# A change to a kernel

A Trainium2 kernel in raw Bass. Each change is traced through the code before it is run; then its result is given, and at the end why.

## The inputs

From the reference program:

~~~python
D_MODEL = 2048
BATCH = 1
SEQ = 512
DEPTH = 1
MIX_W = D_MODEL
ATT_W = MIX_W // 2
HEAD_DIM = 128
N_ATT_HEADS = ATT_W // HEAD_DIM
CONV_W = MIX_W // 4
CONV_TAPS = 3
POOL_W = MIX_W - ATT_W - CONV_W
POOL_WINDOWS = (2, 4, 8, 16)
POOL_GROUP = POOL_W // len(POOL_WINDOWS)
Q_BLOCK = 128
LN_EPS = 1e-5
DEEPNORM_ALPHA = (2 * DEPTH) ** 0.25
DEEPNORM_BETA = (8 * DEPTH) ** -0.25
IN_WIDTHS = (ATT_W, ATT_W, ATT_W, ATT_W, N_ATT_HEADS,
             CONV_W, CONV_W, CONV_W, CONV_W, POOL_W, POOL_W)
IN_W = sum(IN_WIDTHS)
IN_SPLITS = tuple(sum(IN_WIDTHS[:i + 1]) for i in range(len(IN_WIDTHS) - 1))
CHUNK = 64
D_MIX = D_MODEL
ATTN_WIDTH = D_MIX // 2
SSD_WIDTH = D_MIX - ATTN_WIDTH
ATTN_HEAD_DIM = 128
ATTN_Q_HEADS = ATTN_WIDTH // ATTN_HEAD_DIM
ATTN_KV_HEADS = 2
ROPE_THETA = 500000.0
ROPE_PARTIAL_DIV = 4
IDX_HEADS = 16
IDX_HEAD_DIM = 64
IDX_TOPK_MAX = 256
SSD_HEAD_DIM = 64
SSD_HEADS = SSD_WIDTH // SSD_HEAD_DIM
SSD_GROUPS = 4
SSD_STATE = 128
SSD_CONV = 4
def setup_inputs(seed=0):
    out = dict(first_inputs(seed))
    for name, value in second_inputs(seed + 1).items():
        if name != "x":
            out[name + "_2"] = value
    return out
def setup_inputs(seed=0):
    import zlib
    import numpy as np
    out = dict(_drawn_inputs(seed))
    spreads = {}
    factors = {'pool_scale': 4.027, 'conv_b_2': 8.0, 'd_skip_2': 2.692, 'ln_b_2': 5.569}
    for name, (base, spread) in spreads.items():
        noise = np.random.default_rng([zlib.crc32(name.encode()), seed]).standard_normal(out[name].shape)
        drawn = base * np.exp(spread * noise) if base else spread * noise
        out[name] = __import__('jax').numpy.asarray(drawn.astype(out[name].dtype))
    for name, factor in factors.items():
        out[name] = (out[name] * factor).astype(out[name].dtype)
    return out
~~~

## The kernel

This version passes the check below. Parts that the changes do not touch are left out, as marked.

~~~python
from contextlib import ExitStack, contextmanager
import concourse.bass as bass
from concourse import mybir
import numpy as np
P = 128
S = 512
D = 2048
QB = S // P
KT = D // P
UNIT = 1024
UK = UNIT // P
HEADS = 8
SSD_HEADS = 16
GROUPS = 4
# ... lines 15 to 26 left out
T_MISC = T_BACK1 + 16
T_SSD = T_MISC + 1
T_IDX = T_SSD + 6 * GROUPS
T_KV = T_IDX + 8
T_HEAD2 = T_KV + 4
# ... lines 32 to 40 stand in the diff
NPAR = 0
for _name, _n in (("b_f", 1), ("conv_w", 12), ("pool_scale", 4), ("conv_w2", 64), ("conv_b2", 16),
                  ("dt_bias", 1), ("a_log", 1), ("d_skip", 8), ("norm_w", 8), ("inv_count", 16), ("ln1_g", KT), ("ln1_b", KT)):
    PC[_name] = NPAR
    NPAR += _n
class Steps:
    def __init__(self, eng, sem):
        self.eng, self.sem, self.n, self.off = eng, sem, 0, 0
    def __call__(self, ins):
        ins.then_inc(self.sem, 1)
# ... lines 51 to 63 left out
def tile_at(first, n, i=0, per=0):
    return (first + n) // 2 + i * (per // 2), (first + n) % 2
BACK_ORDER = [list(range(12)) + [15, 14, 13, 12], list(range(4)) + list(range(8, 16)) + list(range(4, 8))]
EARLY = 4
def block_kernel(nc, x_t, x_rows, w_fg, stream, params, pool_w, ln1, ln2, rope_idx, rope_qk, out):
    fp32, fp32r = mybir.dt.float32, mybir.dt.float32r
    ACT, ALU, AX = mybir.ActivationFunctionType, mybir.AluOpType, mybir.AxisListType.X
    MULT, ADD, SUB, MIN, MAX = ALU.mult, ALU.add, ALU.subtract, ALU.min, ALU.max
    h_rows = nc.dram_tensor("h_rows", [S, D], fp32, kind="Internal").ap()
    decay_dram = nc.dram_tensor("decay_dram", [2 * SSD_HEADS, S], fp32, kind="Internal").ap()
    cum_dram = nc.dram_tensor("cum_dram", [HEADS, S], fp32, kind="Internal").ap()
    with ExitStack() as ctx:
        def sb(name, shape, dt=fp32):
            return ctx.enter_context(nc.sbuf_tensor(name, shape, dt))
        def sem(name):
            return ctx.enter_context(nc.semaphore(name))
# ... lines 80 to 89 stand in the diff
        gT = sb("gT", [P, S])
        gate = sb("gate", [P, S])
        tmp = sb("tmp", [P, S])
        padded = sb("padded", [P, 16 + S])
# ... lines 94 to 96 left out
        wide = sb("wide", [P, D])
        rope_q = sb("rope_q", [P, 2, S])
        ident = sb("ident", [P, P])
        upper = sb("upper", [P, P])
# ... lines 101 to 104 left out
        cumN = sb("cumN", [P, QB, 16])
        dtN = sb("dtN", [P, QB, 16])
        wN = sb("wN", [P, QB, 16])
        ecumN = sb("ecumN", [P, QB, 16])
        widxN = sb("widxN", [P, QB, 16])
# ... lines 110 to 113 left out
        stats = sb("stats", [P, QB, 4, 6])
        mv = sb("mv", [P, QB, 2])
        rstd = sb("rstd", [P, QB, 2])
# ... lines 117 to 122 stand in the diff
        gamma = probsT[:, :, :].rearrange("p a b -> p (a b)")
        beta = wide[:, :]
        gamma1 = [kT[:, 0, :], kT[:, 1, :], rope_q[:, 0, :], rope_q[:, 1, :]]
        beta1 = [vN[:, 0, :, :].rearrange("p j n -> p (j n)"), vN[:, 1, :, :].rearrange("p j n -> p (j n)"), qT, vT]
        xdt = wide[:, 0:1024].rearrange("p (c f) -> p c f", c=QB)
        states = wide[:, 1024:2048].rearrange("p (c f) -> p c f", c=QB)
# ... lines 129 to 140 stand in the diff
        Z = [[probsT[:, 0, :], probsT[:, 1, :]], [feats[:, 4, :], feats[:, 5, :]]]
        LB = [rope_q[:, 0, :], rope_q[:, 1, :], vN[:, 0, :, :].rearrange("p j n -> p (j n)"), gate[:, :]]
        EB = [probsT[:, 3, :], qT[:, :], kT[:, 0, :], kT[:, 1, :]]
        SQ = [tmp[:, :], probsT[:, 2, :]]
        QI = [probs[:, 0, :], probs[:, 1, :], probs[:, 2, :], probs[:, 3, :], probsT[:, 0, :], probsT[:, 1, :],
              feats[:, 0, :], feats[:, 1, :]]
        RELU = [[tmp, qT, vT], [gT, probsT[:, 2, :], probsT[:, 3, :]]]
        banks = [ctx.enter_context(nc.psum_tensor(f"bank{i}", [P, S], fp32)) for i in range(8)]
        ACC, B, O, M = banks[0:2], banks[2:6], banks[6], banks[7]
# ... lines 150 to 153 left out
        raw_loaded = [sem(f"raw_loaded{s}") for s in range(4)]
        hi_ready, lo_ready, unit_used = sem("hi_ready"), sem("lo_ready"), sem("unit_used")
        acc_taken = sem("acc_taken")
# ... lines 157 to 170 left out
        feat_done = sem("feat_done")
        v_turned, v_ready = sem("v_turned"), sem("v_ready")
        pool_in, pool_done = sem("pool_in"), sem("pool_done")
# ... lines 174 to 180 stand in the diff
        ln1_loaded = [sem(f"ln1_loaded{db}") for db in range(4)]
        decay_kept, decay_loaded = sem("decay_kept"), [sem(f"decay_loaded{r}") for r in range(4)]
        prep_turn, prep_turned = sem("prep_turn"), sem("prep_turned")
        prep_ready, decay_spread = sem("prep_ready"), sem("decay_spread")
        idx_roped, idx_scored, idx_summed = sem("idx_roped"), sem("idx_scored"), sem("idx_summed")
# ... lines 186 to 192 stand in the diff
        @block.sync
        def _(sp):
            def load(m, s):
                sp.dma_start(raw[:, s, :], stream[at(4 * m + s - 2), :, :].rearrange("u p n -> p (u n)"))\
                    .then_inc(raw_loaded[s], 16)
            def load_x(c):
                k0, k1 = X_CUTS[c]
                sp.dma_start(feats[:, k0:k1, :], x_t[:, k0:k1, :]).then_inc(x_loaded[c], 16)
# ... lines 201 to 214 left out
            def load_next(m, s):
                sp.wait_ge(lo_ready, 4 * m + s - 7)
                load(m, s)
            def load_decay(g, of, bufs):
                for r in range(4):
                    row = SSD_HEADS * of + 4 * g + r
                    sp.dma_start(bufs[r], decay_dram[row:row + 1, :].to_broadcast([P, S])).then_inc(decay_loaded[r], 16)
# ... lines 222 to 239 left out
            sp.wait_ge(rows_stored, STORED[1])
        @block.gpsimd
        def _(pool):
# ... lines 243 to 246 left out
            nc.gpsimd.memset(w_hi[:, 0:2, :].bitcast(fp32), 0.0).then_inc(fg_zeroed, 1)
# ... lines 248 to 252 left out
            select(upper[:, :], ALU.is_ge, 0.0, 0, [[1, P]], -1)
            step(nc.gpsimd.memset(last_row[:, :], 0.0))
            select(last_row[:, :], ALU.not_equal, 1.0, -(P - 1), [[0, P]], 1)
            step(nc.gpsimd.memset(padded[:, 0:16], 0.0))
            nc.gpsimd.memset(ones[:, :], 1.0).then_inc(consts, 1)
            def low_part(m, s):
                pool.wait_ge(hi_ready, 4 * m + s - 3)
                nc.gpsimd.tensor_sub(w_lo[:, s, :], raw[:, s, :], w_hi[:, s, :].bitcast(fp32)).then_inc(lo_ready, 1)
            def low_parts(start, end):
# ... lines 262 to 276 stand in the diff
                return nc.tensor.matmul(o, a, b, start=start, stop=stop)
            def turn(o, a):
                k = a.shape[0]
                return nc.tensor.transpose(o, a, ident[0:k, 0:k])
            def project_first():
                pe.wait_ge(first_ready, 2)
                for e in range(KT):
# ... lines 284 to 287 left out
                    hi, lo = w_hi[:, 2 + u, P * k:P * k + P], w_lo[:, 2 + u, P * k:P * k + P]
                    mm(M[:, :], fg_w[:, e, :], planes_hi[:, e, :], e == 0, False)
                    fg_last = mm(M[:, :], fg_w[:, e, :], planes_lo[:, e, :], False, e == KT - 1)
                    if k == UK - 1:
                        fg_last.then_inc(unit_used, 1)
                    mm(ACC[1][:, :], hi, planes_hi[:, e, :], e == 0, False)
                    mm(ACC[1][:, :], hi, planes_lo[:, e, :], False, False)
                    last = mm(ACC[1][:, :], lo, planes_hi[:, e, :], False, e == KT - 1)
                last.then_inc(unit_used, 2)
            def project(tile, acc_before, planes_cut=None, between=None):
                m, p = tile
                if acc_before is not None:
                    pe.wait_ge(acc_taken, acc_before)
                for u in range(2):
                    s = 2 * p + u
                    pe.wait_ge(lo_ready, 4 * m + s - 3)
                    for k in range(UK):
# ... lines 305 to 307 left out
                        hi, lo = w_hi[:, s, P * k:P * k + P], w_lo[:, s, P * k:P * k + P]
                        mm(ACC[p][:, :], hi, planes_hi[:, e, :], e == 0, False)
                        mm(ACC[p][:, :], hi, planes_lo[:, e, :], False, False)
                        last = mm(ACC[p][:, :], lo, planes_hi[:, e, :], False, e == KT - 1)
                    last.then_inc(unit_used, 1)
                    if u == 0 and between is not None:
                        between()
            def project_half(tile, half, acc_before=None):
                m, p = tile
                if acc_before is not None:
                    pe.wait_ge(acc_taken, acc_before)
                tokens = slice(256 * half, 256 * half + 256)
                for u in range(2):
                    s = 2 * p + u
                    if half == 0:
                        pe.wait_ge(lo_ready, 4 * m + s - 3)
                    for k in range(UK):
# ... lines 325 to 327 left out
                        hi, lo = w_hi[:, s, P * k:P * k + P], w_lo[:, s, P * k:P * k + P]
# ... lines 329 to 343 left out
            def head_pv(a, g, dst=O):
                pe.wait_ge(probsT_ready, a + 1)
                for j in range(QB):
                    last = mm(dst[:, P * j:S], vN[:, g, j, :], probsT[:, j, P * j:S], j == 0, j == QB - 1)
                last.then_inc(pv_done, 1)
            def turn_v(dst, src):
                for j in range(QB):
                    last = turn(dst[:, P * j:P * j + P], src[:, P * j:P * j + P])
                last.then_inc(v_turned, 1)
            def turn_head_v(h):
                pe.wait_ge(acc_taken, T_HEAD1 + 4 * h + 3)
                turn_v(M, vT)
            def attn_start1(a):
                pe.wait_ge(acc_taken, T_HEAD1 + 4 * a + 2)
# ... lines 358 to 364 left out
            def turn_cum():
                pe.wait_ge(cum_ready, 1)
                for i in range(QB):
                    last = turn(O[:, 8 * i:8 * i + 8], cumT[0:HEADS, P * i:P * i + P])
                last.then_inc(cum_turned, 1)
# ... lines 370 to 373 left out
            for h in range(1, HEADS):
                a = h - 1
                first = T_HEAD1 + 4 * h
# ... lines 377 to 395 left out
            def pool_window(g):
                pe.wait_ge(pool_in, 4 - g)
                mm(O[:, :], poolw[:, g, :], tmp[:, :]).then_inc(pool_done, 1)
            for n, g in enumerate((3, 2, 1, 0)):
                project(tile_at(T_POOL, 2 * n), T_POOL + 2 * n - 1)
# ... lines 401 to 417 stand in the diff
                            pe.wait_ge(lo_ready, 4 * m + s - 3)
                            for k in range(2):
                                n = 4 * q + 2 * u + k
# ... lines 421 to 441 stand in the diff
            def turn_rows(r):
                pe.wait_ge(rows_scaled, r + 1)
                pe.wait_ge(rest_scaled, r + 1)
                if r == 0:
                    pe.wait_ge(rows_taken, 12)
                if r == 2:
                    pe.wait_ge(rows_taken, 16)
                for b in range(4):
                    if r == 1:
                        pe.wait_ge(planes_ready, 32 + b + 1)
                    if r == 2 and b >= 2:
                        pe.wait_ge(planes_ready, 32 + 4 + b - 1)
                    if r == 3:
                        pe.wait_ge(planes_ready, 32 + 4 + b + 3)
                    for k in range(4):
# ... lines 457 to 463 stand in the diff
            turn_rows(2)
            project_half(tile_at(T_SSD, 0), 0)
            turn_rows(3)
            project_half(tile_at(T_MISC, 0), 1)
            project_half(tile_at(T_SSD, 0), 1)
            def prepare():
                pe.wait_ge(prep_turn, 5)
                srcs = [cumT[:, :]] + [bias[0:SSD_HEADS, k, :] for k in range(4)]
                for k, src in enumerate(srcs):
                    for i in range(QB):
                        c = 64 * k + 16 * i
                        last = turn(M[:, c:c + 16], src[:, P * i:P * i + P])
                last.then_inc(prep_turned, 1)
            def spread_decay():
                pe.wait_ge(prep_ready, 1)
                mm(O[:, 0:64], last_row[:, :], ecumN[:, :, :].rearrange("p c h -> p (c h)")).then_inc(decay_spread, 1)
            def idx_scores(t):
                pe.wait_ge(idx_roped, t + 1)
                for i in range(1, QB):
# ... lines 483 to 485 left out
                    for half in range(2):
                        lanes = slice(64 * half, 64 * half + 64)
                        if t == 0 and SCORES[half][i - 1] is M:
                            pe.wait_ge(ssd_exp, EXP_STEPS * (GROUPS - 1) + 5)
                        mm(SCORES[half][i - 1][:, 0:n], QI[t][lanes, P * i:n], k_idx[lanes, 0:n]).then_inc(idx_scored, 1)
            def ssd_tile(n):
                project(tile_at(T_SSD, n), T_SSD + n - SK - 1)
            def ssd_turn(g):
                xbc = XBC[g % 2]
                pe.wait_ge(silu_done, 4 * g + 4)
                for c in range(QB):
                    chunk = slice(P * c, P * c + P)
                    last = mm(B[0][:, chunk], xbc[:, 0, chunk], xbc[:, 1, chunk])
                last.then_inc(ssd_mm, 1)
                for src, dst in ((0, B[3]), (2, O), (3, M)):
                    if src == 3 and g:
                        pe.wait_ge(ssd_exp, EXP_STEPS * (g - 1) + 5)
                    for c in range(QB):
                        chunk = slice(P * c, P * c + P)
                        last = turn(dst[:, chunk], xbc[:, src, chunk])
                    last.then_inc(ssd_mm, 1)
            def ssd_states(g):
                pe.wait_ge(ssd_vec, VEC_STEPS * g + 3)
                for c in range(QB - 1):
                    dst = (B[3] if c < 2 else O)[:, 256 * (c % 2):256 * (c % 2) + 256]
                    last = mm(dst, vT[:, P * c:P * c + P], states[:, c, :])
                last.then_inc(ssd_mm, 1)
            def ssd_head(g, r):
                pe.wait_ge(ssd_vec, VEC_STEPS * g + 9 + r)
                lanes = slice(64 * (r % 2), 64 * (r % 2) + 64)
                dst, L, E = B[1 + r // 2], LB[r], EB[r]
# ... lines 517 to 562 left out
            pe.wait_ge(acc_taken, T_KV + 4 - SK)
# ... lines 564 to 581 left out
            pe.wait_ge(acc_taken, T_BACK2 - SK)
# ... lines 583 to 585 left out
        def _(act):
            step = Steps(act, act_steps)
            def signal(ins, s, value):
                ins.then_inc(s, 1)
                act.wait_ge(s, value)
            def round_first(u, value):
                act.wait_ge(raw_loaded[2 + u], 16)
                signal(nc.scalar.activation(w_hi[:, 2 + u, :], raw[:, 2 + u, :], ACT.Copy), first_hi, value)
# ... lines 594 to 605 stand in the diff
                signal(nc.scalar.activation(dst, ACC[p][:, :], func), acc_taken, count)
            def take_gate(tile, count):
                take(tile, gate[:, :], count, ACT.Silu)
# ... lines 609 to 617 left out
            def load_cum_row(a):
                act.dma_start(cum_rows, cum_dram[a:a + 1, :].to_broadcast([P, S])).then_inc(cum_loaded, 16)
            def cut_hi(k, value):
                signal(nc.scalar.activation(planes_hi[:, k, :], feats[:, k, :], ACT.Copy), plane_hi, value)
            def cut_early(blk, first):
                act.wait_ge(unit_used, 2 * first - 1)
                act.wait_ge(feat_done, 24 * blk + EARLY)
# ... lines 625 to 642 left out
            act.wait_ge(unit_used, 2)
# ... lines 644 to 708 left out
            def back_and_norm(blk, first, rows_in, after_cut):
                act.wait_ge(unit_used, 2 * first)
                act.wait_ge(feat_done, 16 * blk + 15)
                for n in range(EARLY, KT):
                    if n == KT - 1:
                        turn_round(tile_at(first, 0))
                        turn_round(tile_at(first, 1))
                        act.wait_ge(feat_done, 16 * (blk + 1))
# ... lines 717 to 719 left out
                def load_resid(db):
                    act.dma_start(resid[db % 2][:, :, :],
                                  rows_in[:, S * db:S * db + S].rearrange("(m p) d -> p m d", p=P))\
                        .then_inc(resid_loaded[db % 2], 16)
                if blk:
                    act.wait_ge(rows_stored, STORED[0])
                load_resid(0)
                load_resid(1)
                if blk:
                    for db in range(4):
                        cols = slice(S * db, S * db + S)
                        act.dma_start(gamma1[db][:, :], ln1[0:1, cols].to_broadcast([P, S])).then_inc(ln1_loaded[db], 16)
                        act.dma_start(beta1[db][:, :], ln1[1:2, cols].to_broadcast([P, S])).then_inc(ln1_loaded[db], 16)
                    act.dma_start(gamma, ln2[0:1, :].to_broadcast([P, D])).then_inc(ln_loaded, 16)
                    act.dma_start(beta, ln2[1:2, :].to_broadcast([P, D])).then_inc(ln_loaded, 16)
                for db in range(4):
# ... lines 736 to 744 stand in the diff
                    act.wait_ge(var_ready, n)
                    signal(nc.scalar.activation(rstd[:, r, 0:1], mv[:, r, 1:2], ACT.Sqrt, bias=EPS), root_ready, n)
                def scale_rows(r, part):
                    n = 4 * blk + r + 1
                    act.wait_ge(rstd_ready, n)
# ... lines 750 to 758 stand in the diff
                    for b in range(4):
                        n, bank = 4 * r + b + 1, TURNED[r][b]
                        if b < 2:
                            act.wait_ge(rows_turned, n)
                            for k in range(4):
                                cols, e = bank[:, P * k:P * k + P], 4 * b + k
                                ins = nc.scalar.activation(cols, cols, ACT.Identity,
# ... lines 766 to 773 left out
                def store_z(r):
                    act.wait_ge(rest_scaled, r + 1)
                    act.dma_start(h_rows[P * r:P * r + P, :], row(r)).then_inc(rows_stored, 16)
                if blk == 0:
# ... lines 778 to 784 left out
                    turn_round(tile_at(first, 14))
                    cut_turned(1)
                    turn_round(tile_at(first, 15))
                    root(3)
                    scale_rows(3, half_row(3, 0))
                    cut_turned(2)
                    cut_turned(3)
                    for r in range(QB):
                        store_z(r)
# ... lines 794 to 800 stand in the diff
            back_and_norm(0, T_BACK1, x_rows, {EARLY: lambda: turn_round(tile_at(T_POOL, 7))})
            SK = BACK_TILES
            act.wait_ge(planes_ready, 48)
            turn_round(tile_at(T_MISC, 0))
            take(tile_at(T_MISC, 0), gT[:, :], T_MISC - SK + 1)
            R = [bias[0:SSD_HEADS, k, :] for k in range(4)]
# ... lines 807 to 810 left out
            act.wait_ge(prep_turn, 3)
            step(nc.scalar.activation(R[1], R[1], ACT.Exp))
# ... lines 813 to 842 stand in the diff
            def ssd_root(g):
                act.wait_ge(ssd_mm, MM_STEPS * g + 10)
                n = EXP_STEPS * g + 5
                signal(nc.scalar.activation(gT[:, :], M[:, :], ACT.Ln, bias=EPS, scale=1.0 / 256), ssd_exp, n)
# ... lines 847 to 857 left out
            for it in range(GROUPS + 1):
                for k in range(6):
                    ssd_tile(it, k)
# ... lines 861 to 867 stand in the diff
            turn_round(t)
            act.dma_start(rope_q[:, :, :], rope_qk).then_inc(rope_q_loaded, 16)
            ssd_root(GROUPS - 1)
            act.wait_ge(feat_done, 16 + 2 * GROUPS)
            take(t, QI[6], T_IDX - SK + 7)
            t = tile_at(T_IDX, 7)
            turn_round(t)
            take(t, QI[7], T_IDX - SK + 8)
# ... lines 876 to 893 left out
            def head_tiles2(h):
# ... lines 895 to 907 left out
                act.wait_ge(feat_done, 16 + 2 * GROUPS + h)
# ... lines 909 to 915 left out
        def _(dve):
            V = nc.vector
            step = Steps(dve, dve_steps)
            def signal(ins, s, value):
                ins.then_inc(s, 1)
                dve.wait_ge(s, value)
            def stt(o, a, scalar, b, op0, op1):
                return V.scalar_tensor_tensor(out=o, in0=a, scalar=scalar, in1=b, op0=op0, op1=op1)
            def waited():
                dve.sem_inc(waits_passed, 1)
            def col(name, i=0):
                return par[:, at(PC[name] + i)]
# ... lines 928 to 1011 left out
            def conv_mixer(j):
                dve.wait_ge(acc_taken, T_CONV + 4 * j + 4)
# ... lines 1014 to 1026 left out
            for n, g in enumerate((3, 2, 1, 0)):
# ... lines 1028 to 1030 left out
                dve.wait_ge(acc_taken, T_POOL + 2 * n + 2)
                src = padded
                for lev in range(g + 1):
                    dst = bufs[lev % 2]
                    sh = 1 << lev
                    step(V.tensor_add(dst[:, 16:16 + S], src[:, 16:16 + S], src[:, 16 - sh:16 - sh + S]))
                    src = dst
# ... lines 1038 to 1044 left out
            def back_and_norm(blk, first):
                def take_rows(db, r):
                    signal(stt(feats[:, 4 * r + db, :], resid[db % 2][:, r, :], ALPHA, BACK_SETS[blk][db % 2][r][:, :],
                               MULT, ADD), rows_taken, 16 * blk + 4 * db + r + 1)
                    step(V.bn_stats(stats[:, r, db, :], feats[:, 4 * r + db, :]))
                def scales(r):
                    n = 4 * blk + r + 1
                    dve.wait_ge(root_ready, n)
                    step(V.reciprocal(rstd[:, r, 0:1], rstd[:, r, 0:1]))
# ... lines 1054 to 1066 stand in the diff
                    else:
                        dve.wait_ge(unit_used, 2 * (first + 16))
                    take_rows(3, r)
                    signal(V.bn_aggr(mv[:, r, :], stats[:, r, :, :]), var_ready, 4 * blk + r + 1)
                def scale_rest(r):
                    part = half_row(r, 1)
                    signal(V.tensor_scalar(part, part, rstd[:, r, 0:1], rstd[:, r, 1:2], MULT, ADD), rest_scaled, r + 1)
                def scale_turned(r):
                    for b in (2, 3):
                        dve.wait_ge(rows_turned, 4 * r + b + 1)
                        for k in range(4):
                            cols, e = TURNED[r][b][:, P * k:P * k + P], 4 * b + k
                            ins = V.tensor_scalar(cols, cols, col("ln1_g", e), col("ln1_b", e), MULT, ADD)
# ... lines 1080 to 1088 left out
                def finish_resid(db):
                    dve.wait_ge(resid_loaded[db % 2], 16 * (2 * blk + db // 2 + 1))
                    if blk:
                        x = resid[db % 2][:, :, :]
                        dve.wait_ge(ln1_loaded[db], 32)
                        step(V.tensor_mul(x, x, gamma1[db][:, :].unsqueeze(1).to_broadcast([P, QB, S])))
                        step(V.tensor_add(x, x, beta1[db][:, :].unsqueeze(1).to_broadcast([P, QB, S])))
                for db in range(3):
                    finish_resid(db)
                    dve.wait_ge(unit_used, 2 * (first + 4 * db + 4))
# ... lines 1099 to 1122 left out
                else:
                    dve.wait_ge(ln_loaded, 32)
# ... lines 1125 to 1129 left out
            SK = BACK_TILES
            def rope(dst, src, lanes, table, mask, ins_signal, value, scratch):
# ... lines 1132 to 1135 left out
                ins = V.tensor_add(dst[0:lanes, :], dst[0:lanes, :], scratch[0:lanes, :])
# ... lines 1137 to 1142 left out
            R = [bias[0:SSD_HEADS, k, :] for k in range(4)]
            dve.wait_ge(acc_taken, T_MISC - SK + 1)
# ... lines 1145 to 1154 left out
            for c in range(QB):
                chunk = slice(P * c, P * c + P)
                step(V.tensor_tensor_scan(cumT[:, chunk], R[2][:, chunk], R[1][:, chunk], 0.0, MULT, ADD))
            for c in range(QB):
                chunk, end = slice(P * c, P * c + P), P * c + P - 1
                ins = V.tensor_scalar(R[1][:, chunk], cumT[:, chunk], -1.0, cumT[:, end:end + 1], MULT, ADD)
                if c < QB - 1:
                    step(ins)
                else:
# ... lines 1164 to 1197 stand in the diff
                signal(V.tensor_copy(vT[:, :], B[3][:, :]), ssd_vec, vv0 + 1)
                for t, src in ((0, O), (1, M)):
                    dve.wait_ge(ssd_mm, mm0 + 3 + t)
                    for col_of, dst in ((dtN, xdt), (wN, states)):
                        for h in range(2):
                            d = dst[:, :, P * t + 64 * h:P * t + 64 * h + 64]
                            x = src[:, :].rearrange("p (c f) -> p c f", c=QB)[:, :, 64 * h:64 * h + 64]
                            ins = V.tensor_mul(d, x, col_of[:, :, at(4 * g + 2 * t + h)].to_broadcast([P, QB, 64]))
                            if col_of is wN and h:
                                signal(ins, ssd_vec, vv0 + 2 + t)
                            else:
                                step(ins)
            def segments(g, r, value):
                dve.wait_ge(decay_loaded[r], 32 * (g + 1))
                for c in range(QB):
                    cols = LB[r][:, P * c:P * c + P]
                    ins = V.tensor_scalar(cols, cols, cumN[:, c, at(4 * g + r)], 0.0, SUB, MIN)
                    if c < QB - 1:
                        step(ins)
                    else:
                        signal(ins, ssd_vec, VEC_STEPS * g + value)
            def operands(g, r, value):
                dve.wait_ge(ssd_exp, EXP_STEPS * g + r + 1)
                L, E = LB[r], EB[r]
                step(V.tensor_mul(L, L, B[0][:, :]))
                signal(V.tensor_mul(E, E, XBC[g % 2][:, 1, :]), ssd_vec, VEC_STEPS * g + value)
            def ssd_carry(g):
                dve.wait_ge(ssd_mm, MM_STEPS * g + 5)
                step(V.tensor_copy(states[:, 1, :], B[3][:, 0:256]))
                for c in (1, 2):
                    new, old = states[:, c + 1, :], states[:, c, :]
                    dec = chunk_decay[:, c, at(4 * g, 4)].unsqueeze(2).to_broadcast([P, 4, 64])
                    step(V.tensor_mul(new.rearrange("p (h f) -> p h f", h=4), old.rearrange("p (h f) -> p h f", h=4), dec))
                    ins = V.tensor_add(new, new, (B[3][:, 256:512] if c == 1 else O[:, 0:256]))
                    if c == 1:
                        step(ins)
                    else:
                        signal(ins, ssd_vec, VEC_STEPS * g + 4)
            def ssd_gated(g):
                dve.wait_ge(ssd_mm, MM_STEPS * g + 9)
                dve.wait_ge(acc_taken, T_SSD - SK + 6 * g + 6)
                for t in range(2):
                    sq, z = SQ[t], Z[g % 2][t]
                    step(stt(sq, XBC[g % 2][:, 2 + t, :], col("d_skip", 2 * g + t), B[1 + t][:, :], MULT, ADD))
                    step(V.tensor_mul(z, z, sq))
                    ins = V.tensor_mul(sq, z, z)
                    if t:
                        signal(ins, ssd_vec, VEC_STEPS * g + 13)
                    else:
                        step(ins)
            def ssd_normed(g):
                dve.wait_ge(ssd_exp, EXP_STEPS * g + 6)
# ... lines 1250 to 1290 stand in the diff
            def sum_scores(t):
                for i in range(1, QB):
                    for half in range(2):
# ... lines 1294 to 1296 left out
                        relu, wi = RELU[half][i - 1][:, 0:w], widxN[:, i, 2 * t + half:2 * t + half + 1]
                        if t == 0 and half == 0:
                            ins = V.tensor_scalar(bias[:, i, 0:w], relu, wi, None, MULT)
                        else:
                            ins = stt(bias[:, i, 0:w], relu, wi, bias[:, i, 0:w], MULT, ADD)
                        signal(ins, idx_summed, n)
            def rope_q_idx(t):
                dve.wait_ge(acc_taken, T_IDX - SK + t + 1)
# ... lines 1305 to 1328 left out
            dve.wait_ge(acc_taken, T_KV - SK + 2)
            rope(kT[:, 0, :], kT[:, 0, :], P, rope_q, swap16, None, 0, padded[:, 16:16 + S])
            rope(kT[:, 1, :], kT[:, 1, :], P, rope_q, swap16, k_roped, 1, padded[:, 16:16 + S])
            def rope_head(h):
                dve.wait_ge(acc_taken, T_HEAD2 - SK + 2 * h + 1)
# ... lines 1334 to 1414 left out
    put("conv_w2", np.stack([a["conv_w_2"][0][:, c:c + P] for c in xbc_tiles]).transpose(2, 0, 1).reshape(P, 64))
    put("conv_b2", np.stack([a["conv_b_2"][0][c:c + P] for c in xbc_tiles]).T)
# ... lines 1417 to 1443 left out
~~~

## The check

Each version is built for the chip and then run in the instruction-level simulator with its race detector on. The run must end, and the outputs must be finite and agree with the reference within bounds. A version can fail by a data race, a semaphore race, a deadlock, NaN or inf, wrong values, a read of memory that it has not written, or a refusal by the build. The simulator fills memory that was never written with NaN and refuses most reads of bytes that still belong to an earlier tile. The race detector takes semaphore waits and drains, with what follows from them, as order. Queue order serves between TensorE's matmuls and transposes, except in the row-tile case below; on another engine it does not order a compute instruction's write after an earlier compute instruction's read, whatever the distance. It also counts as data races, when nothing orders them, two engines on one PSUM bank and 32-partition quadrant, reads included; two matmuls from different row tiles of one tiling mode into one bank and quadrant; and two Pool instructions in which different Q7 cores both read or both write the same 16 partitions, the cores being counted from each operand's start partition. A wait on an engine's compute instruction covers its earlier compute instructions. Most reads of SBUF or PSUM bytes last written under another tensor's name are refused, padding included.

## Change 1, to the kernel above

~~~diff
--- before.py
+++ after.py
@@ -32,9 +32,11 @@
 T_BACK2 = T_HEAD2 + 2 * HEADS
 T_END = T_BACK2 + 16
 ROUNDS = T_END // 2
-NORM_CUTS = [(0, 1024, 1536, D)] * (QB - 1) + [(0, 640, 1344, D)]
 HALF = D // 2
-STORED = [16 * QB, 16 * QB + 16 * 3 * QB]
+NORM_CUTS = [(0, 1024, D)] * (QB - 1) + [(0, 1024, 1536, D)]
+STORED = [16 * QB, 16 * QB + 16 * (2 * QB + 1)]
+LAST_ORDER = [6, 4, 7, 5]
+ROW_UNITS = [[4, 5, 6, 7], [2, 3, 4, 6, 7, 5]]
 BACK_TILES = 16
 X_CUTS = [(0, 2), (2, 4), (4, 8), (8, 12), (12, KT)]
 PC = {}
@@ -80,10 +82,13 @@
         planes_hi = sb("planes_hi", [P, KT, S], fp32r)
         planes_lo = sb("planes_lo", [P, KT, S], fp32r)
         feats = sb("feats", [P, KT, S])
+        raw_at = nc.sbuf_base
         raw = sb("raw", [P, 4, UNIT])
         w_hi = sb("w_hi", [P, 4, UNIT], fp32r)
         w_lo = sb("w_lo", [P, 4, UNIT], fp32r)
+        kT_at = nc.sbuf_base
         kT = sb("kT", [P, 2, S])
+        vN_at = nc.sbuf_base
         vN = sb("vN", [P, 2, QB, P])
         qT = sb("qT", [P, S])
         vT = sb("vT", [P, S])
@@ -117,6 +122,10 @@
         top8 = sb("top8", [P, QB, 8])
         ea = sb("ea", [SSD_HEADS, 1])
         table_of = sb("table_of", [P, 1])
+        late_hi = [nc.alloc_sbuf_tensor_at("late_hi0", [P, UNIT], fp32r, offset=kT_at),
+                   nc.alloc_sbuf_tensor_at("late_hi1", [P, UNIT], fp32r, offset=vN_at)]
+        late_lo = [nc.alloc_sbuf_tensor_at("late_lo0", [P, UNIT], fp32r, offset=raw_at + 2 * 4 * UNIT),
+                   nc.alloc_sbuf_tensor_at("late_lo1", [P, UNIT], fp32r, offset=raw_at + 3 * 4 * UNIT)]
         causal = rope_q[:, 1, :]
         cum_rows = rope_q[:, 0, :]
         poolw = probsT[:, 0, :].rearrange("p (g d) -> p g d", g=4)
@@ -129,12 +138,12 @@
         resid = [bias, probs]
         fg_raw = vN[:, 0, 0, :].rearrange("p (k c) -> p k c", k=KT)
         fg_w = w_hi[:, 0:2, :].rearrange("p s (k c) -> p (s k) c", c=P)
-        def norm_part(r, i):
-            return feats[:, 4 * r:4 * r + 4, :].rearrange("p a b -> p (a b)")[:, NORM_CUTS[r][i]:NORM_CUTS[r][i + 1]]
         def row(r):
             return feats[:, 4 * r:4 * r + 4, :].rearrange("p a b -> p (a b)")
         def half_row(r, i):
             return row(r)[:, HALF * i:HALF * i + HALF]
+        def norm_part(r, i):
+            return row(r)[:, NORM_CUTS[r][i]:NORM_CUTS[r][i + 1]]
         rope_i = feats[:, 6:8, :]
         k_idx = vN[:, 1, :, :].rearrange("p j n -> p (j n)")
         XBC = [probs, feats]
@@ -174,7 +183,7 @@
         resid_loaded = [sem("resid_loaded0"), sem("resid_loaded1")]
         ln_loaded, rows_taken = sem("ln_loaded"), sem("rows_taken")
         var_ready, root_ready, rstd_ready = sem("var_ready"), sem("root_ready"), sem("rstd_ready")
-        rows_scaled, rows_normed = sem("rows_scaled"), sem("rows_normed")
+        rows_scaled = sem("rows_scaled")
         rest_normed, rows_summed = sem("rest_normed"), sem("rows_summed")
         rows_turned, rows_stored = sem("rows_turned"), sem("rows_stored")
         rest_scaled, act_scaled, bank_scaled = sem("rest_scaled"), sem("act_scaled"), sem("bank_scaled")
@@ -186,7 +195,7 @@
         relu_done = sem("relu_done")
         keys_found, keys_taken = sem("keys_found"), sem("keys_taken")
         k_roped, q_roped = sem("k_roped"), sem("q_roped")
-        conv_done, silu_done = sem("conv_done"), sem("silu_done")
+        silu_done = sem("silu_done")
         ssd_mm, ssd_vec, ssd_exp = sem("ssd_mm"), sem("ssd_vec"), sem("ssd_exp")
         MM_STEPS, VEC_STEPS, EXP_STEPS = 10, 13, 6
         block = ctx.enter_context(nc.Block())
@@ -262,15 +271,14 @@
                 with pool.Fori(start, end) as m:
                     for s in range(4):
                         low_part(m, s)
-            def norm_rows2():
-                pool.wait_ge(ln_loaded, 32)
-                for r in range(QB):
-                    part = norm_part(r, 0)
-                    pool.wait_ge(rows_scaled, QB + r + 1)
-                    step(nc.gpsimd.tensor_mul(part, part, gamma[:, 0:NORM_CUTS[r][1]]))
-                    nc.gpsimd.tensor_add(part, part, beta[:, 0:NORM_CUTS[r][1]]).then_inc(rows_normed, 1)
-            low_parts(1, ROUNDS)
-            norm_rows2()
+            low_parts(1, ROUNDS - 1)
+            for n, v in enumerate(LAST_ORDER):
+                pool.wait_ge(hi_ready, 4 * (ROUNDS - 1) - 3 + n)
+                if v >= 6:
+                    ins = nc.gpsimd.tensor_sub(late_lo[v - 6][:, :], raw[:, v - 4, :], late_hi[v - 6][:, :].bitcast(fp32))
+                else:
+                    ins = nc.gpsimd.tensor_sub(w_lo[:, v - 4, :], raw[:, v - 4, :], w_hi[:, v - 4, :].bitcast(fp32))
+                ins.then_inc(lo_ready, 1)
         @block.tensor
         def _(pe):
             def mm(o, a, b, start=True, stop=True):
@@ -401,17 +409,20 @@
                 if n:
                     pool_window(g + 1)
                 project(tile_at(T_POOL, 2 * n + 1), T_POOL + 2 * n)
-            def back_products(blk, db, n, s, k, r):
+            def back_products(blk, db, n, s, k, r, end):
                 e, rows, o = BACK_ORDER[blk][n], slice(P * r, P * r + P), BACK_SETS[blk][db % 2][r][:, :]
-                hi, lo = w_hi[:, s, S * k:S * k + S], w_lo[:, s, S * k:S * k + S]
+                if blk and db == 3 and n >= 12:
+                    hi, lo = late_hi[n // 2 - 6][:, S * k:S * k + S], late_lo[n // 2 - 6][:, S * k:S * k + S]
+                else:
+                    hi, lo = w_hi[:, s, S * k:S * k + S], w_lo[:, s, S * k:S * k + S]
                 mm(o, planes_hi[:, e, rows], hi, n == 0, False)
                 mm(o, planes_hi[:, e, rows], lo, False, False)
-                return mm(o, planes_lo[:, e, rows], hi, False, n == KT - 1)
+                return mm(o, planes_lo[:, e, rows], hi, False, end)
             def project_back(blk, first, after_unit, after_row_block):
                 for db in range(4):
                     if db >= 2:
                         pe.wait_ge(rows_taken, 16 * blk + 4 * (db - 1))
-                    for q in range(4 if db < 3 else 2):
+                    for q in range(4 if db < 3 else (2, 1)[blk]):
                         m, p = tile_at(first, 4 * db + q)
                         for u in range(2):
                             s = 2 * p + u
@@ -421,21 +432,21 @@
                                 if db == 0:
                                     pe.wait_ge(planes_ready, (16 if blk == 0 else 48) + n + 1)
                                 for r in range(QB):
-                                    last = back_products(blk, db, n, s, k, r)
+                                    last = back_products(blk, db, n, s, k, r, n == KT - 1)
                             last.then_inc(unit_used, 1)
                             if db == 0 and 2 * q + u in after_unit:
                                 after_unit[2 * q + u]()
                 for r in range(QB):
-                    for v in range(4):
-                        m, p = tile_at(first, 14 + v // 2)
+                    for v in ROW_UNITS[blk]:
+                        m, p = tile_at(first, 12 + v // 2)
                         s = 2 * p + v % 2
                         if r == 0:
-                            pe.wait_ge(lo_ready, 4 * m + s - 3)
+                            pe.wait_ge(lo_ready, 4 * m - 3 + (LAST_ORDER.index(v) if blk and v >= 4 else s))
                         for k in range(2):
-                            last = back_products(blk, 3, 8 + 2 * v + k, s, k, r)
+                            last = back_products(blk, 3, 2 * v + k, s, k, r, v == ROW_UNITS[blk][-1] and k == 1)
                         if r == QB - 1:
                             last.then_inc(unit_used, 1)
-                        elif v == 3:
+                        elif v == ROW_UNITS[blk][-1]:
                             last.then_inc(rows_summed, 1)
                         if (r, v) in after_row_block:
                             after_row_block[r, v]()
@@ -457,7 +468,7 @@
                         last = turn(TURNED[r][b][:, P * k:P * k + P], feats[:, 4 * r + b, P * k:P * k + P])
                     last.then_inc(rows_turned, 1)
             project_back(0, T_BACK1, {0: lambda: pool_window(0)},
-                         {(2, 0): lambda: turn_rows(0), (3, 2): lambda: turn_rows(1)})
+                         {(2, 4): lambda: turn_rows(0), (3, 6): lambda: turn_rows(1)})
             SK = BACK_TILES
             pe.wait_ge(rows_taken, 14)
             project_half(tile_at(T_MISC, 0), 0, T_MISC - SK - 1)
@@ -594,12 +605,17 @@
             def round_unit(m, s):
                 act.wait_ge(unit_used, 4 * m + s - 3)
                 act.wait_ge(raw_loaded[s], 16 * m if s < 2 else 16 * (m + 1))
-                signal(nc.scalar.activation(w_hi[:, s, :], raw[:, s, :], ACT.Copy), hi_ready, 4 * m + s - 3)
-            def turn_round(tile, end=False):
+                value = 4 * m - 3 + (LAST_ORDER.index(s + 4) if isinstance(m, int) and m == ROUNDS - 1 else s)
+                signal(nc.scalar.activation(w_hi[:, s, :], raw[:, s, :], ACT.Copy), hi_ready, value)
+            def round_late(v, n):
+                act.wait_ge(raw_loaded[v - 4], 16 * ROUNDS)
+                act.wait_ge(rows_taken, 16 + 8)
+                signal(nc.scalar.activation(late_hi[v - 6][:, :], raw[:, v - 4, :], ACT.Copy), hi_ready,
+                       4 * (ROUNDS - 1) - 3 + n)
+            def turn_round(tile):
                 m, p = tile
-                if not end:
-                    for u in range(2):
-                        round_unit(m + 1, 2 * p + u)
+                for u in range(2):
+                    round_unit(m + 1, 2 * p + u)
             def take(tile, dst, count, func=ACT.Copy):
                 m, p = tile
                 act.wait_ge(unit_used, 4 * m + 2 * p + 2)
@@ -736,9 +752,15 @@
                     if db in (1, 2):
                         act.wait_ge(rows_taken, 16 * blk + 4 * db)
                         load_resid(db + 1)
-                    for q in ((2, 3), range(4), range(4), (0, 1))[db]:
-                        t = tile_at(first, 4 * db + q)
-                        turn_round(t, end=t[0] + 1 >= ROUNDS)
+                    if blk and db == 3:
+                        for n, v in enumerate(LAST_ORDER):
+                            if v >= 6:
+                                round_late(v, n)
+                            else:
+                                round_unit(ROUNDS - 1, v - 4)
+                    else:
+                        for q in ((2, 3), range(4), range(4), (0, 1))[db]:
+                            turn_round(tile_at(first, 4 * db + q))
                 load_table(ACT.Sqrt)
                 def root(r):
                     n = 4 * blk + r + 1
@@ -750,9 +772,8 @@
                     signal(nc.scalar.activation(part, part, ACT.Identity, bias=rstd[:, r, 1:2], scale=rstd[:, r, 0:1]),
                            rows_scaled, n)
                 def store_rows(r):
-                    for i, ready, value in ((1, rest_normed, 2 * r + 1), (0, rows_normed, r + 1),
-                                            (2, rest_normed, 2 * r + 2)):
-                        act.wait_ge(ready, value)
+                    for i in range(len(NORM_CUTS[r]) - 1):
+                        act.wait_ge(rest_normed, 2 * r + i + 1)
                         act.dma_start(out[P * r:P * r + P, NORM_CUTS[r][i]:NORM_CUTS[r][i + 1]], norm_part(r, i))\
                             .then_inc(rows_stored, 16)
                 def cut_turned(r):
@@ -794,7 +815,6 @@
                 else:
                     for r in range(QB):
                         root(r)
-                        scale_rows(r, norm_part(r, 0))
                         if r:
                             store_rows(r - 1)
                     store_rows(QB - 1)
@@ -813,30 +833,30 @@
             signal(nc.scalar.activation(R[2], cumT[:, :], ACT.Exp), prep_turn, 4)
             act.dma_start(decay_dram[0:SSD_HEADS, :], cumT[:, :]).then_inc(decay_kept, 16)
             act.dma_start(decay_dram[SSD_HEADS:2 * SSD_HEADS, :], R[2]).then_inc(decay_kept, 16)
+            def ssd_silu(it, k):
+                act.wait_ge(acc_taken, T_SSD - SK + 6 * it + k + 1)
+                xbc = XBC[it % 2][:, k, :]
+                signal(nc.scalar.activation(xbc, xbc, ACT.Silu), silu_done, 4 * it + k + 1)
             def ssd_tile(it, k):
                 n = 6 * it + k
-                t = tile_at(T_SSD, n)
-                turn_round(t)
+                m, p = tile_at(T_SSD, n)
+                round_unit(m + 1, 2 * p)
+                if it < GROUPS and 1 <= k <= 4:
+                    ssd_silu(it, k - 1)
+                round_unit(m + 1, 2 * p + 1)
                 if k == 0 and it >= 2:
                     ssd_root(it - 2)
                 if it == GROUPS:
                     if k == 0:
                         act.wait_ge(feat_done, 16 + 2 * (it - 1))
-                    take(t, QI[k], T_SSD - SK + n + 1)
-                    return
-                if k < 4:
-                    if 4 * it + k:
-                        act.wait_ge(conv_done, 4 * it + k)
-                    take(t, padded[:, 16:16 + S], T_SSD - SK + n + 1)
-                    act.wait_ge(conv_done, 4 * it + k + 1)
-                    xbc = XBC[it % 2][:, k, :]
-                    signal(nc.scalar.activation(xbc, xbc, ACT.Silu), silu_done, 4 * it + k + 1)
-                else:
+                    take((m, p), QI[k], T_SSD - SK + n + 1)
+                elif k >= 4:
                     if it >= 2:
                         act.wait_ge(feat_done, 16 + 2 * (it - 1))
                     if it == 1:
                         act.wait_ge(rows_stored, STORED[0])
-                    take(t, Z[it % 2][k - 4], T_SSD - SK + n + 1, ACT.Silu)
+                    act.wait_ge(acc_taken, T_SSD - SK + n)
+                    take((m, p), Z[it % 2][k - 4], T_SSD - SK + n + 1, ACT.Silu)
             def ssd_exps(g, r):
                 act.wait_ge(ssd_vec, VEC_STEPS * g + 5 + r)
                 signal(nc.scalar.activation(LB[r], LB[r], ACT.Exp), ssd_exp, EXP_STEPS * g + r + 1)
@@ -861,7 +881,7 @@
                     if it == 1 and k == 0:
                         act.wait_ge(rows_stored, STORED[0])
                         act.dma_start(rope_i, rope_idx).then_inc(rope_i_loaded, 16)
-                    if it and k == 1:
+                    if it and k == 2:
                         for r in range(4):
                             ssd_exps(it - 1, r)
             t = tile_at(T_IDX, 6)
@@ -1054,13 +1074,12 @@
                     signal(V.tensor_scalar(rstd[:, r, 1:2], mv[:, r, 0:1], rstd[:, r, 0:1], -1.0, MULT, MULT),
                            rstd_ready, n)
                 def norm_rows(r):
-                    c = NORM_CUTS[r][1]
-                    rest = row(r)[:, c:D]
-                    step(stt(rest, rest, mv[:, r, 0:1], gamma[:, c:D], SUB, MULT))
-                    for i in (1, 2):
+                    for i in range(len(NORM_CUTS[r]) - 1):
+                        c0, c1 = NORM_CUTS[r][i], NORM_CUTS[r][i + 1]
                         part = norm_part(r, i)
-                        signal(stt(part, part, rstd[:, r, 0:1], beta[:, NORM_CUTS[r][i]:NORM_CUTS[r][i + 1]], MULT, ADD),
-                               rest_normed, 2 * r + i)
+                        step(stt(part, part, mv[:, r, 0:1], gamma[:, c0:c1], SUB, MULT))
+                        signal(stt(part, part, rstd[:, r, 0:1], beta[:, c0:c1], MULT, ADD),
+                               rest_normed, 2 * r + i + 1)
                 def row_done(r):
                     if r < QB - 1:
                         dve.wait_ge(rows_summed, (QB - 1) * blk + r + 1)
@@ -1164,34 +1183,33 @@
                     signal(ins, prep_turn, 3)
             dve.wait_ge(prep_turn, 4)
             signal(V.tensor_mul(R[1], R[1], R[0]), prep_turn, 5)
-            dve.wait_ge(prep_turned, 1)
-            for k, dst in enumerate((cumN, dtN, wN, ecumN, widxN)):
-                ins = V.tensor_copy(dst[:, :, :], M[:, 64 * k:64 * k + 64].rearrange("p (c h) -> p c h", c=QB))
-                if k < 4:
-                    step(ins)
-                else:
-                    signal(ins, prep_ready, 1)
+            def take_prepared():
+                dve.wait_ge(prep_turned, 1)
+                for k, dst in enumerate((cumN, dtN, wN, ecumN, widxN)):
+                    ins = V.tensor_copy(dst[:, :, :], M[:, 64 * k:64 * k + 64].rearrange("p (c h) -> p c h", c=QB))
+                    if k < 4:
+                        step(ins)
+                    else:
+                        signal(ins, prep_ready, 1)
             def take_decay():
                 dve.wait_ge(decay_spread, 1)
                 step(V.tensor_copy(chunk_decay[:, :, :], O[:, 0:64].rearrange("p (c h) -> p c h", c=QB)))
             def conv_tile(n):
                 it, k = divmod(n, 6)
-                if it < GROUPS and k >= 4:
-                    return
-                dve.wait_ge(acc_taken, T_SSD - SK + n + 1)
                 if it == GROUPS:
+                    dve.wait_ge(acc_taken, T_SSD - SK + n + 1)
                     rope(QI[k], QI[k], P, rope_i, swap8, idx_roped, k + 1, padded[:, 16:16 + S])
                     return
-                if k < 4:
-                    dst = XBC[it % 2][:, k, :]
-                    ch = 4 * it + k
-                    step(V.tensor_scalar(dst, padded[:, 16:16 + S], col("conv_w2", 4 * ch + 3), col("conv_b2", ch), MULT, ADD))
-                    for c in (2, 1, 0):
-                        ins = stt(dst, padded[:, 13 + c:13 + c + S], col("conv_w2", 4 * ch + c), dst, MULT, ADD)
-                        if c:
-                            step(ins)
-                        else:
-                            signal(ins, conv_done, 4 * it + k + 1)
+                dve.wait_ge(unit_used, 2 * (T_SSD + n) + 2)
+                dve.wait_ge(acc_taken, T_SSD - SK + n)
+                src, dst, ch = ACC[(T_SSD + n) % 2], XBC[it % 2][:, k, :], 4 * it + k
+                step(V.tensor_scalar(dst, src[:, :], col("conv_w2", 4 * ch + 3), col("conv_b2", ch), MULT, ADD))
+                for back in (1, 2, 3):
+                    ins = stt(dst[:, back:S], src[:, 0:S - back], col("conv_w2", 4 * ch + 3 - back), dst[:, back:S], MULT, ADD)
+                    if back < 3:
+                        step(ins)
+                    else:
+                        signal(ins, acc_taken, T_SSD - SK + n + 1)
             def ssd_rows(g):
                 mm0, vv0 = MM_STEPS * g, VEC_STEPS * g
                 dve.wait_ge(ssd_mm, mm0 + 2)
@@ -1250,41 +1268,40 @@
                 for t in range(2):
                     signal(stt(feats[:, HEADS + 2 * g + t, :], Z[g % 2][t], col("norm_w", 2 * g + t), gT[:, :],
                                MULT, MULT), feat_done, 17 + 2 * g + t)
-            for it in range(GROUPS + 1):
+            conv_tile(0)
+            take_prepared()
+            conv_tile(1)
+            conv_tile(2)
+            take_decay()
+            conv_tile(3)
+            for it in range(1, GROUPS + 1):
                 g = it - 1
                 if it >= 2:
                     ssd_gated(it - 2)
-                if it >= 1:
-                    conv_tile(6 * it - 1)
+                else:
+                    dve.wait_ge(rows_stored, STORED[0])
+                conv_tile(6 * it)
                 if it >= 2:
                     ssd_normed(it - 2)
-                if it >= 1:
-                    ssd_rows(g)
-                    scores = B[0][:, :].rearrange("p (c n) -> p c n", c=QB)
-                    step(V.tensor_mul(scores, scores, upper[:, :].unsqueeze(1).to_broadcast([P, QB, P])))
-                if it == 1:
-                    dve.wait_ge(rows_stored, STORED[0])
-                conv_tile(6 * it)
-                if it >= 1:
-                    ssd_carry(g)
-                    for r in range(4):
-                        segments(g, r, 5 + r)
+                ssd_rows(g)
+                scores = B[0][:, :].rearrange("p (c n) -> p c n", c=QB)
+                step(V.tensor_mul(scores, scores, upper[:, :].unsqueeze(1).to_broadcast([P, QB, P])))
                 conv_tile(6 * it + 1)
+                ssd_carry(g)
+                for r in range(4):
+                    segments(g, r, 5 + r)
                 if it == 1:
                     dve.wait_ge(rope_i_loaded, 16)
                     rope(k_idx, k_idx, 64, rope_i, swap8, None, 0, bias[:, 0, :])
                     step(V.tensor_copy(k_idx[64:128, :], k_idx[0:64, :]))
                 conv_tile(6 * it + 2)
-                if it == 0:
-                    take_decay()
-                if it >= 1:
-                    operands(g, 0, 9)
-                    operands(g, 1, 10)
+                operands(g, 0, 9)
+                operands(g, 1, 10)
                 conv_tile(6 * it + 3)
-                if it >= 1:
-                    operands(g, 2, 11)
-                    operands(g, 3, 12)
-                conv_tile(6 * it + 4)
+                operands(g, 2, 11)
+                operands(g, 3, 12)
+                if it == GROUPS:
+                    conv_tile(6 * it + 4)
             ssd_gated(GROUPS - 1)
             conv_tile(6 * GROUPS + 5)
             ssd_normed(GROUPS - 1)
~~~

### Trace

1. The hunks, in order.
- Constants: NORM_CUTS has two parts (three in the last row); STORED[1] follows; LAST_ORDER and ROW_UNITS are new.
- Allocation: `late_hi` overlays kT and vN; `late_lo` overlays raw slots 2 and 3.
- `norm_part` moves; `rows_normed` and `conv_done` go.
- Pool: `norm_rows2` goes; the last round runs in LAST_ORDER.
- PE: `back_products` takes `end`; the last column block uses ROW_UNITS; the turn_rows keys change.
- ACT: `round_unit` values, `round_late`, and no end case in `turn_round`; row stores wait on `rest_normed`.
- ACT SSD: `ssd_silu`; `ssd_tile` no longer takes k<4 for it < GROUPS; exps move to k==2.
- DVE: `norm_rows` does whole rows; `take_prepared`; `conv_tile` reads ACC directly; the SSD loop is reordered.

2. Last-round numbering. The first tile's fg work counts as tile 0. The left-out constants are not needed exactly: T_END = T_BACK2 + 16, and an even T_BACK2 (126 if the head tiles start at 1) makes ROUNDS = 71. Tiles 12 to 15 are then (69,0), (69,1), (70,0), (70,1). The hi_ready values are 277+n: v=6 gives 277, v=4 gives 278, v=7 gives 279, v=5 gives 280, and Pool waits for the same values. Round 69 ends at 276. PE waits for 275, 276, then 278, 277, 279, 280. The counts agree.

3. Does the last column block cover all of K? For blk 1, q=0 gives n=0..3; v=2,3,4,6,7,5 gives 4..7, 8, 9, 12..15, 10, 11. Stop falls on v=5, k=1. The unit count is 278 after tile 12 and 284 after six more, which is DVE's `2 * (first + 16)`. For blk 0, v=4..7 gives n=8..15, as before, and the keys (2,4), (3,6) are the old (2,0), (3,2).

4. Are late buffers free and written under their own name? kT and vN hold gamma1 and beta1 for db 0 and 1. `act.wait_ge(rows_taken, 16 + 8)` is db 1, r=3, which follows `finish_resid(1)` on DVE. PE reads only `late_hi` and `late_lo`, written whole by ACT and Pool. Pool's `late_lo` write is in place over the raw slot that it reads, after ACT's hi_ready, and no later load refills that slot. The last-round ACT order waits for unit_used 277 and 278, which PE reaches in tile 12 before any last-round unit. This closes.

5. Norm of the output rows. `norm_rows` computes (x-mean)*gamma, then *rstd+beta, for each part, with rest_normed 2r+1, 2r+2, and a third in row 3. `store_rows` waits for the same numbers. There are 2*4+1 = 9 stores, matching STORED[1]. The removed ACT scaling and Pool part have no remaining waiter in the printed lines.

6. acc_taken now has two incrementing engines. Can the increments race? DVE's k<4 increment follows `dve.wait_ge(acc_taken, T_SSD - SK + n)`; ACT's k>=4 one follows `act.wait_ge(acc_taken, T_SSD - SK + n)`. Tiles 24 onwards follow tile 23, both ACT's. The sequence is a chain, so this closes.

7. The new convolution. The unit_used wait 2(T_SSD+n)+2 is the old `4*m+2*p+2`. Weight 4ch+3-back with shift back equals the old padded offsets 13+c; columns below back see zero. Each stt has one PSUM input, which the Trainium skill's limit for VectorE allows. PE's tile n+2 waits for the count that the last stt raises, so the bank is not shared in time. XBC rewrites for it>=2 come after `ssd_gated(it-2)`, which waits for ssd_mm 9 of that group; for it=1, the STORED[0] wait precedes conv_tile(6).

8. First group. DVE runs conv 0, take_prepared, conv 1, conv 2, take_decay, conv 3. PE finishes T_SSD tile 0 before `prepare()` can matter, and prep_turn 5 is already signalled. Where PE places prepare and spread_decay among tiles is left out, so that is not decided here.

9. Middle trip, it=2. DVE: gated(0), conv_tile(12), normed(0), rows(1), conv 13, carry and segments, conv 14, operands, conv 15. ACT at k=0: two rounds, then ssd_root(0), no take. conv_tile(12) needs only PE's tile and acc_taken from tile 11, so it does not depend on normed(0). ACT's wait for feat_done 16+2*1=18 comes at k=4, after normed(0) gave 17 and 18. ACT's exps after k==2 need segments, which DVE does before conv 14. No cycle shows.

10. Last trip, it=4. Does the same order hold where ACT still takes the tile? DVE runs `ssd_gated(2)`, then `conv_tile(24)`. divmod(24, 6) is (4, 0), so the branch is `it == GROUPS`, which begins `dve.wait_ge(acc_taken, T_SSD - SK + n + 1)`, i.e. T_SSD-SK+25. Only after it comes `ssd_normed(2)`.
The only instruction that raises acc_taken to that value is ACT's `take((m, p), QI[k], T_SSD - SK + n + 1)` with n=24.

11. What does ACT wait for before that take? In `ssd_tile(4, 0)`: the two rounds, `ssd_root(2)`, then, for k == 0, `act.wait_ge(feat_done, 16 + 2 * (it - 1))` = 22. The increments are `feat_done, 17 + 2 * g + t`: g=0 gives 17, 18; g=1 gives 19, 20; g=2 gives 21, 22. The first sixteen are the first block's features. So 22 needs both increments of `ssd_normed(2)`, and before it the count is 20.

12. Can anything else release either side? `ssd_normed(2)` stands after `conv_tile(24)` in DVE's own stream, so DVE does not reach it. ACT does not reach the take. Before the change, `ssd_normed(it - 2)` preceded `conv_tile(6 * it)`, so feat_done reached 22 first. Later feat_done increments, such as the head outputs, also lie beyond this point. The cycle is ACT → feat_done 22 → DVE → acc_taken → ACT, whatever the timing.

13. Weighing. The late buffers, acc_taken chain and convolution arithmetic close on printed waits. Moving conv_tile ahead of ssd_normed is harmless for it=2 and 3, where conv_tile no longer needs ACT, but at it=GROUPS it makes a certain cycle. The left-out PE order cannot break it. The forecast is a hang at the start of the index-query tiles, before any output row is stored.

Verdict before the run: it deadlocks (chance of passing: 3 in 100).

### Result

The version deadlocked.

~~~text
DeadlockException: Deadlock detected!
simulate(): machine quiescent with 19 timeline(s) still parked — deadlock:
  Core 0: ACT waits for DVE, DVE waits for ACT.
  The program has branches, so an instruction said to be still to come may never run.
  Core 0: ACT is stuck at I-9143 (EventSemaphore, just before kernel.py:622): feat_done (Sem140) is 20 and must be >= 22. DVE I-11087 (TensorScalarPtr, kernel.py:943) would add 1, but comes 6 instructions after I-11077, where DVE is stuck; 6 more instructions would add to it.
  Core 0: DVE is stuck at I-11077 (EventSemaphore, just before kernel.py:1152): acc_taken (Sem107) is 82 and must be >= 83. ACT I-9144 (Activation, kernel.py:622) would add 1, but comes 1 instruction after I-9143, where ACT is stuck; 17 more instructions would add to it.
  Core 0: SP is stuck at I-230 (DMACopy, kernel.py:205): lo_ready (Sem105) is 198 and must be >= 199. PL I-335 (TensorTensor, kernel.py:269) adds 1 on each pass of its loop, and PL is stuck in that loop at I-343; 7 more instructions would add to
~~~

## Trying a fix

Steps 10 to 12 found this cycle: ACT's feat_done 20 of 22 needs `ssd_normed(2)`, and DVE's acc_taken 82 of 83 is `conv_tile(24)`, standing before it. Only the last trip's first tile must follow `ssd_normed`; the ACT wait protects buffers and stays.

~~~diff
--- before.py
+++ after.py
@@ -1281,7 +1281,10 @@
                 else:
                     dve.wait_ge(rows_stored, STORED[0])
-                conv_tile(6 * it)
+                if it < GROUPS:
+                    conv_tile(6 * it)
                 if it >= 2:
                     ssd_normed(it - 2)
+                if it == GROUPS:
+                    conv_tile(6 * it)
                 ssd_rows(g)
                 scores = B[0][:, :].rearrange("p (c n) -> p c n", c=QB)
~~~

`ssd_normed(2)` needs only `ssd_root(2)`, which ACT issues before its feat_done wait, so 22 arrives and the take raises acc_taken to 83. The final `conv_tile(29)` before `ssd_normed(3)` is harmless, since its take waits for no group 3 feature. No count changes. The main risk is a second fault in the late buffers or output rows, which the run had not reached; their printed counts close, so a pass is more likely. Chance of passing: 77 in 100.

The patched version passed the check.

The run confirms the cure, though it was not run on a chip; no early call that could run is given up. "Only the last trip's first tile must follow `ssd_normed`" is false: tiles 25 to 29 must too, since ACT takes them after the same wait, and already do. "Needs only `ssd_root(2)`" omits `ssd_gated(2)`, and that the root gives ssd_exp 18 is a guess at left-out lines. `ssd_normed` first in every trip would also close it, with more order.

## Why change 1 failed

The deciding rule comes from the code: two in-order streams each wait for a later instruction of the other, so no timing frees them. Before the change `ssd_normed(it - 2)` preceded `conv_tile(6 * it)`, so the feature count was reached first. A chip would hang too: the Trainium skill's page on debugging hangs names unsatisfiable semaphore waits as a cause.

The trace in hindsight. Steps 10 to 12 decided it, and the message confirms them.

Recounted, the 277 to 280 order, the unit counts 278 and 284, the nine stores and the 18 and 22 of feat_done agree with the code. One clause of step 13 is false: that at it=2 and 3 `conv_tile` no longer needs ACT. Its `dve.wait_ge(acc_taken, T_SSD - SK + n)` still needs ACT's take of the previous trip's last tile, as step 9 says of tile 11. What it no longer needs is an ACT take of the same trip, so the verdict stands.

Step 8 left the place of `prepare` and `spread_decay` open because those PE lines are left out. The failing run got past that point, and the repair does not touch it. The late buffers and the last-round order of steps 2 to 4 were not reached in the failing run; the patched version keeps those lines and passed.

To carry over. When a software-pipelined loop is reordered so that a call moves ahead of another on one engine, trace the last trip separately if the call takes a different branch there. Check whether that branch waits for an engine that itself waits for the call left behind.
